# A change to a kernel

A Trainium2 kernel in raw Bass. Each change is traced through the code before it is run; then its result is given, and at the end why.

## The inputs

From the reference program:

~~~python
D_MODEL = 1024
BATCH = 1
SEQ = 1024
DEPTH = 1
DEC_BATCH = 8
DEC_SEQ = 4
PAST_LEN = 1024
PAGE_SIZE = 128
HEAD_DIM = 64
NSA_HEADS = 8
NSA_GROUPS = 2
NSA_HPG = NSA_HEADS // NSA_GROUPS
RET_HEADS = 4
RET_DK = 64
RET_DV = 64
MEM_HEADS = 4
N_MEM = 256
CMP_BLK = 32
CMP_STRIDE = 16
CMP_HID = 256
SLC_BLK = 64
N_SEL = 16
WINDOW = 512
Q_BLK = 128
RET_CHUNK = 128
N_EXPERTS = 32
TOP_K = 4
D_FF = 1024
SWIGLU_LIMIT = 7.0
SWIGLU_ALPHA = 1.702
MOE_BLK = 128
EPS = 1e-6
NEG = -1e30
BIG = 1e9
ROPE_BASE = 10000.0
SLC_RATIO = SLC_BLK // CMP_STRIDE
CMP_OVL = CMP_BLK // CMP_STRIDE - 1
NSA_Q_COLS = NSA_HEADS * HEAD_DIM
NSA_KV_COLS = 2 * NSA_GROUPS * HEAD_DIM
NSA_GATE_COLS = 3 * NSA_HEADS
RET_QK_COLS = RET_HEADS * RET_DK
RET_V_COLS = RET_HEADS * RET_DV
MEM_Q_COLS = MEM_HEADS * HEAD_DIM
SPLIT_SIZES = (NSA_Q_COLS, NSA_KV_COLS, NSA_KV_COLS, NSA_KV_COLS, NSA_GATE_COLS,
               RET_QK_COLS, RET_QK_COLS, RET_V_COLS, RET_V_COLS, MEM_Q_COLS)
~~~

The reference program's inputs, by name, type and shape:

~~~text
x_prompt: float32 [1, 1024, 1024]
x_sample: float32 [8, 4, 1024]
mem_prompt: float32 [1, 256, 1024]
cache_cmp_kv: float32 [1, 80, 128, 2, 2, 64]
cache_slc_kv: float32 [1, 80, 128, 2, 2, 64]
cache_win_kv: float32 [1, 8, 512, 2, 2, 64]
state_ret: float32 [1, 8, 4, 64, 64]
cache_mem_kv: float32 [1, 8, 256, 2, 4, 64]
page_table: int32 [8, 8]
norm1_g: float32 [1, 1024]
w_in: float32 [1, 1024, 2584]
q_norm_g: float32 [1, 64]
k_norm_cmp_g: float32 [1, 64]
k_norm_slc_g: float32 [1, 64]
k_norm_win_g: float32 [1, 64]
cmp_pe_k: float32 [1, 32, 64]
cmp_w1_k: float32 [1, 2048, 256]
cmp_w2_k: float32 [1, 256, 64]
cmp_pe_v: float32 [1, 32, 64]
cmp_w1_v: float32 [1, 2048, 256]
cmp_w2_v: float32 [1, 256, 64]
ret_norm_g: float32 [1, 64]
mem_norm_g: float32 [1, 1024]
w_mem_kv: float32 [1, 1024, 512]
mem_q_norm_g: float32 [1, 64]
mem_k_norm_g: float32 [1, 64]
w_out: float32 [1, 1024, 1024]
norm2_g: float32 [1, 1024]
w_router: float32 [1, 1024, 32]
b_router: float32 [1, 32]
w_up: float32 [1, 32, 1024, 2048]
b_up: float32 [1, 32, 2048]
w_down: float32 [1, 32, 1024, 1024]
b_down: float32 [1, 32, 1024]
~~~

## The kernel

This version passes the check below. Parts that the changes do not touch are left out, as marked.

~~~python
import concourse.bass as bass
from concourse import mybir
from contextlib import ExitStack
ALU = mybir.AluOpType
ACT = mybir.ActivationFunctionType
AX = mybir.AxisListType
F32 = mybir.dt.float32
BF16 = mybir.dt.bfloat16
I32 = mybir.dt.int32
P = 128
D = 1024
KC = D // P
S = 1024
PT = S // P
DB, QS = 8, 4
SR = DB * QS
T = S + SR
NT = PT + 1
HD = 64
G, HPG = 2, 4
# ... lines 21 to 23 left out
CQ, CKC, CKS, CKW, CGT, CRQ, CRK, CRV, CRG, CMQ = 0, 512, 768, 1024, 1280, 1304, 1560, 1816, 2072, 2328
EPS = 1e-6
NEG = -1e30
NCMP = 63
HID = 256
PAGES, PAGE = 8, 128
POOL_PAGES = (1, 4, 7)
# ... lines 31 to 93 left out
    nm = np.full((P, 2, SR), NEG)
    for half in range(2):
# ... lines 96 to 103 left out
    rs = np.zeros((P, 2, P)); rs[tok, 0, p] = 1; rs[16 + tok, 1, p] = 1
# ... lines 105 to 112 left out
    at, packed = {}, []
    tab["part"] = p.astype(f)[:, None]
    tab["quarter"] = (p // 32).astype(f)[:, None]
    early = ("ident", "cos", "sin", "dmaskT", "xi", "zeta", "decay", "quarter", "part", "expert", "blk")
# ... lines 117 to 134 left out
def bc(ap, n):
    return ap.unsqueeze(2).broadcast_to([ap.shape[0], ap.shape[1], n])
# ... lines 137 to 140 left out
        for pg in pages:
# ... lines 142 to 153 left out
def phase_project(nc, k):
    i, o, at, C = k.i, k.o, k.at, k.C
    NA = NT + MT
    REST = (IN - 2048) // 4
    SL = [(0, 512), (512, 512), (1024, 512), (1536, 512), (2048, 368), (2416, 168)]
    slices = lambda t: SL if t < NT else [(0, 512)] if t < NA - 1 else [(0, 256), (256, 256)]
    zs = lambda t: 6 * min(t, NT) + max(t - NT, 0) + (t == NA)
    pg = lambda t: 4 * min(t, NT) + max(t - NT, 0)
    with ExitStack() as ctx:
        sb = lambda n, s, d=F32: ctx.enter_context(nc.sbuf_tensor(n, s, d))
        ps = lambda n, s, d=F32: ctx.enter_context(nc.psum_tensor(n, s, d))
        sem = k.sem
# ... lines 166 to 188 left out
        s_w = [sem(f"w_in_loaded{n}") for n in range(len(SL) + 1)]
        s_w0 = [sem(f"w_in_rows_loaded{j}") for j in range(4)]
        s_x = sem("x_loaded")
# ... lines 192 to 195 left out
        s_pt, s_ptev = sem("post_transposed"), sem("post_evicted")
# ... lines 197 to 206 left out
        steps = lambda t, n: [n] if t < NT else [1, 2, 3, 4, 5] if n == 0 else []
# ... lines 208 to 211 left out
            def load_x(t):
                if t >= 1:
                    sp.wait_ge(s_xs, t)
                sp.dma_start(xb[:rows(t), :], xsrc(t)).then_inc(s_x, 16)
# ... lines 216 to 519 left out
            def link(ins):
                n_dc[0] += 1
                ins.then_inc(s_dc, 1)
                dve.wait_ge(s_dc, n_dc[0])
# ... lines 524 to 614 left out
def phase_compress(nc, k):
    i, o, at, C, B = k.i, k.o, k.at, k.C, k.B
# ... lines 617 to 619 left out
    with ExitStack() as ctx:
        sb = lambda n, s, d=F32: ctx.enter_context(nc.sbuf_tensor(n, s, d))
        ps = lambda n, s, d=F32: ctx.enter_context(nc.psum_tensor(n, s, d))
        sem = k.sem
# ... lines 624 to 637 left out
        st = of_v[:, 3072:4096].rearrange("p (i b d) -> p i b d", i=2, b=DB)
# ... lines 639 to 643 left out
        tp = [ps(f"ctp{j}", [P, 4, P]) for j in range(3)]
# ... lines 645 to 647 left out
        s_w = [k.s_key_w, sem("value_weights_loaded")]
        s_s, s_x, s_xo = sem("cmp_small_loaded"), k.s_pairs, k.s_pool_pairs
        s_xa = [None] + [sem(f"act_pairs_loaded{j}") for j in range(2)]
        s_t, s_te = sem("pairs_transposed"), [sem("pairs_evicted_dve"), sem("pairs_evicted_act")]
        s_b, s_be = sem("pe_bias_done"), sem("pe_bias_evicted")
        s_m, s_g = sem("hidden_done"), sem("gelu_done")
# ... lines 654 to 852 left out
            def link(ins):
                n_dc[0] += 1
                ins.then_inc(s_dc, 1)
                dve.wait_ge(s_dc, n_dc[0])
# ... lines 857 to 947 left out
def phase_prompt(nc, k):
    i, o, at, C, B = k.i, k.o, k.at, k.C, k.B
# ... lines 950 to 978 left out
    NPT, LAG = 4, 2
# ... lines 980 to 984 left out
    with ExitStack() as ctx:
        sb = lambda n, s, d=F32: ctx.enter_context(nc.sbuf_tensor(n, s, d))
        ps = lambda n, s, d=F32: ctx.enter_context(nc.psum_tensor(n, s, d))
        sem = k.sem
# ... lines 989 to 994 left out
        PTs = [spare[1][:, 512 * j:512 * j + 512] for j in range(NPT)]
        Pc = spare[2][:, 0:8 * NCMP].rearrange("p (h n) -> p h n", h=8)
        nm, den, rs = sb("neg_max", [P, 4, 4]), sb("den", [P, 4, 4]), sb("p_scale", [P, 4, 4])
# ... lines 998 to 1002 left out
        s_sc, s_nm, s_ex, s_p = sem("scores_done"), sem("neg_max_ready"), sem("exp_done"), sem("p_scaled")
        s_t, s_te = sem("p_transposed"), sem("pT_evicted")
        s_rt, s_re = sem("ret_transposed"), sem("ret_evicted")
        s_pv, s_o = sem("value_step_done"), sem("attn_out_copied")
# ... lines 1007 to 1144 left out
        def _(act):
            def exponentials(x):
# ... lines 1147 to 1154 left out
                if kind == "M":
                    if qt:
                        act.wait_ge(s_t, last_step[("M", qt - 1, 0)] + 1)
                    for h in range(4):
                        c0 = 512 * (h % 2) + 256 * (h // 2)
# ... lines 1160 to 1167 left out
                for g in range(G):
                    if wide(x) and g:
                        act.wait_ge(s_nm, ex_by[x])
                    src = sc[g][:, 0:w] if wide(x) else t[:, 512 * g:512 * g + w]
# ... lines 1172 to 1184 left out
            for t in range(NT):
                act.wait_ge(s_rt, t + 1)
                src = op[t % 2][:, 0:2 * P].rearrange("p (m x) -> p m x", m=2)[:, :, :rows(t)]
# ... lines 1188 to 1198 left out
        def _(dve):
            n_dc = [0]
            def link(ins):
                n_dc[0] += 1
                ins.then_inc(s_dc, 1)
                dve.wait_ge(s_dc, n_dc[0])
            def maxima(x):
                kind, qt, c = UNITS[x]
                t, r = sc[x % 2], x % 4
                dve.wait_ge(s_sc, ex_by[x] - wide(x))
                if x >= 4:
                    dve.wait_ge(s_ex, ex_by[x - 4])
                red = lambda out, src: nc.vector.tensor_reduce(out, src, AX.X, ALU.max, negate=True)
                if kind == "C":
                    s3 = t[:, 0:8 * NCMP].rearrange("p (h n) -> p h n", h=8)
                    link(red(cst[:, 0, :], s3))
                    if qt:
                        dve.wait_ge(s_t, last_step[("C", qt - 1, 0)] + 1)
                    ins = nc.vector.tensor_tensor(Pc[:], s3, bc(cst[:, 0, :], NCMP), ALU.add)
                elif kind == "M":
                    ins = red(nm[:, r, :].rearrange("p (i a) -> p a i", a=2), t[:].rearrange("p (a i n) -> p a i n", a=2, i=2))
                elif not wide(x):
                    ins = red(nm[:, r, 0:2], t[:].rearrange("p (g n) -> p g n", g=G)[:, :, 0:width(kind, qt)])
                else:
                    red(nm[:, r, 0:1], sc[0][:, 0:width(kind, qt)]).then_inc(s_nm, 1)
                    dve.wait_ge(s_sc, ex_by[x])
                    ins = red(nm[:, r, 1:2], sc[1][:, 0:width(kind, qt)])
                ins.then_inc(s_nm, 1)
            def scale(x):
                kind, qt, c = UNITS[x]
                r = x % 4
                dve.wait_ge(s_ex, ex_by[x])
                if kind == "C":
                    link(nc.vector.tensor_reduce(cst[:, 1, :], Pc[:], AX.X, ALU.add))
                    link(nc.vector.reciprocal(cst[:, 1, :], cst[:, 1, :]))
                    branch = k.gate[:, qt, :].rearrange("p (g c x) -> p c g x", g=G, x=3)[:, :, :, 0]
                    link(nc.vector.tensor_tensor(cst[:, 2, :].rearrange("p (c g) -> p c g", g=G),
                                                 cst[:, 1, :].rearrange("p (c g) -> p c g", g=G), branch, ALU.mult))
                    if qt == 0:
                        link(nc.vector.tensor_scalar(cst[:, 2, :], cst[:, 2, :], B[:, at["anycmp"]], None, ALU.mult))
                    ins = nc.vector.tensor_tensor(Pc[:], Pc[:], bc(cst[:, 2, :], NCMP), ALU.mult)
                elif kind == "M":
                    link(nc.vector.reciprocal(rs[:, r, :], den[:, r, :]))
                    ins = nc.vector.tensor_tensor(Pm[:], Pm[:], bc(rs[:, r, :], 256), ALU.mult)
                else:
                    link(nc.vector.reciprocal(rs[:, r, 0:G], den[:, r, 0:G]))
                    w, b = width(kind, qt), base(kind)
                    for g in range(G):
                        p = pbuf(qt, c)[:, g, b:b + w]
                        gt = (g * HPG + c) * 3 + (1 if kind == "L" else 2)
                        ins = nc.vector.tensor_scalar(p, p, rs[:, r, g:g + 1], k.gate[:, qt, gt:gt + 1], ALU.mult, ALU.mult)
                ins.then_inc(s_p, 1)
            def output(n):
                qt = n // 2
                q = slice(qt * P, qt * P + P)
                if n % 2 == 0:
                    dve.wait_ge(s_pv, last_step[("M", qt, 0)] + 1)
                    nc.vector.tensor_copy(k.mixT[:, 6:8, q], op[(qt + 1) % 2][:, 0:256].rearrange("p (i x) -> p i x", i=2)).then_inc(s_o, 1)
                else:
                    dve.wait_ge(s_pv, last_q[qt] + 1)
                    nc.vector.tensor_copy(k.mixT[:, 0:4, q], op[qt % 2][:].rearrange("p (c x) -> p c x", c=HPG)).then_inc(s_o, 1)
            ends = [e for qt in range(PT) for e in (last_step[("M", qt, 0)], last_q[qt])]
            nc.vector.tensor_copy(identb[:], C[:, at["ident"]])
# ... lines 1262 to 1266 left out
            nc.vector.tensor_copy(cmpb[:], B[:, at["cmpmask"]].rearrange("p (t n) -> p t n", t=PT)).then_inc(s_m, 1)
# ... lines 1268 to 1284 left out
def load_caches(eng, k, pool):
    for b in range(DB // 2):
        for pg in range(PAGES):
            if (pg in POOL_PAGES) != pool:
                continue
            n = b * PAGES + pg
            page = eng.value_load(k.pages[0:1, n:n + 1], min_val=0, max_val=k.i["cache_slc_kv"].shape[1] - 1)
            src = k.i["cache_slc_kv"][0, bass.ds(page, 1)].rearrange("o t k g d -> (o t) (k g d)")
            eng.dma_start(k.nat[:, b, pg, :], src).then_inc(k.s_cache_pool if pool else k.s_cache, 16)
# ... lines 1294 to 1313 stand in the diff
        ps = lambda n, s, d=F32: ctx.enter_context(nc.psum_tensor(n, s, d))
        sem = k.sem
        nat, natw = k.nat, k.natw
        flat = lambda t: t.rearrange("p t x -> p (t x)")
        nat_m = [flat(t)[:, n * 1024:n * 1024 + 1024].rearrange("p (m x) -> p m x", m=MT) for t in (k.rg[:], k.oret[:]) for n in range(2)]
        nat_m += [t[:, 0:S].rearrange("p (m x) -> p m x", m=MT) for t in (k.ksT, k.kwT)]
        nat_m += [flat(t)[:, 0:1024].rearrange("p (m x) -> p m x", m=MT) for t in (k.vs, k.vw)]
        kT = sb("cacheT", [P, 2, 4, 512])
        Qf = sb("Qf", [P, 2, P])
        Qm_all = k.qT[:, 0, 512:1024]
        Qm = lambda b, m: Qm_all[:, (2 * b + m) * 32:(2 * b + m + 1) * 32]
# ... lines 1325 to 1331 stand in the diff
        sS, sW, sN = ps("sS", [P, 1024]), ps("sW", [P, 512]), ps("sN", [P, 512])
        tp = [ps(f"stp{j}", [P, 4, P]) for j in range(3)]
        ob = ps("sob", [P, 512])
        s_z, s_q, s_mem = sem("queries_zeroed"), sem("queries_spread"), sem("memory_rows_loaded")
        s_t, s_te = sem("cache_transposed"), [sem("cacheT_evicted_dve"), sem("cacheT_evicted_act")]
        s_kb, s_n, s_h = sem("chunk_scored"), sem("new_and_cmp_scored"), sem("heads_summed")
        s_nm, s_ex, s_hp, s_sb = sem("s_neg_max"), sem("s_exp_done"), sem("cmp_normed"), sem("s_scores_read")
        s_p, s_pm, s_pt, s_pe = sem("s_p_scaled"), sem("mem_p_scaled"), sem("s_p_transposed"), [sem("s_pT_dve"), sem("s_pT_act")]
# ... lines 1340 to 1380 stand in the diff
            four = range(4)
            def turn(ch):
                st, j = CHUNKS[ch]
                if ch == 0:
                    pe.wait_ge(k.s_cache, 16 * NB * (len(sp_pages) + 1))
                    pe.wait_ge(k.s_cache_pool, 16 * NB * len(POOL_PAGES))
                if ch == 3:
# ... lines 1388 to 1396 stand in the diff
                    for m in four:
                        if st == 2:
                            src = nat_m[2 * u + j][:, m % 2, (m // 2) * P:(m // 2 + 1) * P]
                        else:
                            src = nat[:, u, 4 * j + m, 0:P] if j < 2 else natw[:, u, m, 0:P]
                        mm = nc.tensor.transpose(tp[n % 3][:, m, :], src, ident)
                    mm.then_inc(s_t, 1)
            def score(ch):
                st, j = CHUNKS[ch]
                for e in range(2):
                    pe.wait_ge(s_te[e], evicted(4 * ch + 4, e))
# ... lines 1408 to 1417 left out
                mm.then_inc(s_kb, 1)
            def new_rows(st):
# ... lines 1420 to 1422 left out
                nc.tensor.matmul(sN[:, 0:SR], Qf[:, st, :], k.ksT[:, S:T], start=True, stop=True)
                nc.tensor.matmul(sN[:, SR:2 * SR], Qf[:, st, :], k.kwT[:, S:T], start=True, stop=True)
                nc.tensor.matmul(sN[:, 128:152], B[:SR, at["rowsel"]][:, st * P:st * P + P], k.gate[:SR, PT, :],
                                 start=True, stop=True).then_inc(s_n, 1)
            def sum_heads(st):
# ... lines 1428 to 1458 stand in the diff
                mm.then_inc(s_pv, 1)
            def turn_out(st):
                pe.wait_ge(s_og, 1 if st == 0 else 3)
                nc.tensor.transpose(sW[:, 0:P], og, ident).then_inc(s_ot, 1)
# ... lines 1463 to 1478 left out
            values(0)
            pe.wait_ge(s_sb, 1)
            new_rows(1)
            pe.wait_ge(s_pm, 1)
            for m in range(2):
# ... lines 1484 to 1490 stand in the diff
                        mm = nc.tensor.matmul(ob[32 * x:32 * x + 32, 256 * y:256 * y + 256], PTs[:, 0, m * P + 32 * x:m * P + 32 * x + 32],
                                              nat_m[2 * x + y][:, m, 256:512], start=m == 0, stop=m == 1)
            mm.then_inc(s_pv, 1)
            turn(5)
            pe.wait_ge(s_og, 2)
            pe.wait_ge(s_mix, 1)
            for n in range(4):
                mm = nc.tensor.transpose(sW[:, n * P:n * P + P], om[:, n * P:n * P + P], ident)
# ... lines 1499 to 1508 stand in the diff
            turn_p(1)
            values(1)
            turn_out(1)
        def evict_keys(eng, copy, ch, e):
            for u in range(4):
                n = 4 * ch + u
                if turned_by[n] != e:
                    continue
                eng.wait_ge(s_t, n + 1)
                if ch >= 2:
                    eng.wait_ge(s_kb, ch - 1)
                copy(kT[:, ch % 2, u, :], tp[n % 3][:].rearrange("p a b -> p (a b)")).then_inc(s_te[e], 1)
        @block.scalar
        def _(act):
# ... lines 1523 to 1547 stand in the diff
            def link(ins):
                n_dc[0] += 1
                ins.then_inc(s_dc, 1)
                dve.wait_ge(s_dc, n_dc[0])
            mx = lambda out, src: nc.vector.tensor_reduce(out, src, AX.X, ALU.max, negate=True)
            def cmp_softmax(st):
# ... lines 1554 to 1556 left out
                mx(nm[:, st, 0:1], sN[:, 64:64 + NCMP]).then_inc(s_nm, 1)
                link(nc.vector.tensor_reduce(gr[:, st, :], gm[:].rearrange("p (h x) -> p x h", x=3), AX.X, ALU.add))
                dve.wait_ge(s_ex, 1 if st == 0 else 5)
                link(nc.vector.reciprocal(rs[:, st, 0:1], den[:, st, 0:1]))
                nc.vector.tensor_scalar(Pr[:, CM:], Pr[:, CM:], rs[:, st, 0:1], None, ALU.mult).then_inc(s_hp, 1)
            def select_blocks(st):
# ... lines 1563 to 1565 left out
                link(nc.vector.tensor_reduce(ps14, imp[:, 4:60].rearrange("p (j r) -> p j r", r=4), AX.X, ALU.add))
                link(nc.vector.tensor_tensor(ps14, ps14, imp[:, 8:64].rearrange("p (j r) -> p j r", r=4)[:, :, 0], ALU.add))
                link(nc.vector.tensor_reduce(sel[:, 0, 14:15], ps14, AX.X, ALU.min))
                link(nc.vector.tensor_scalar(eq, ps14, sel[:, 0, 14:15], None, ALU.is_equal))
# ... lines 1570 to 1601 stand in the diff
                    h = slice(64 * g, 64 * g + 64)
                    src = sW[h, 0:P].rearrange("p (b y c q) -> p b y c q", b=NB, y=2, q=QS)[:, :, g]
                    dst = k.mixT[h, 0:4, S + 16 * st:S + 16 * st + 16].rearrange("p c (b q) -> p b c q", q=QS)
                    last = nc.vector.tensor_copy(dst, src)
                last.then_inc(s_mix, 1)
# ... lines 1607 to 1609 left out
            for st in range(2):
                for g in range(G):
                    h = slice(64 * g, 64 * g + 64)
                    src = k.qT[h, :, S + 16 * st:S + 16 * st + 16].rearrange("p c (b q) -> p b c q", q=QS)
                    dst = Qf[h, st, :].rearrange("p (b y c q) -> p b y c q", b=NB, y=2, q=QS)[:, :, g]
                    nc.vector.tensor_copy(dst, src)
            for a in range(2):
                h = slice(64 * a, 64 * a + 64)
                for m in range(2):
                    for y in range(2):
                        dst = Qm_all[h].rearrange("p (x y m r) -> p x y m r", x=4, y=2, m=2)[:, :, y, m, 16 * y + (2 * m + a) * QS:16 * y + (2 * m + a + 1) * QS]
                        src = k.mqT[h, m, S:T].rearrange("p (x y q) -> p x y q", y=2, q=QS)[:, :, y]
                        last = nc.vector.tensor_copy(dst, src)
            last.then_inc(s_q, 1)
            cmp_softmax(0)
            evict_keys(dve, nc.vector.tensor_copy, 0, 0)
# ... lines 1626 to 1643 stand in the diff
            nc.vector.tensor_copy(om, ob[:]).then_inc(s_og, 1)
            evict_keys(dve, nc.vector.tensor_copy, 5, 0)
            dve.wait_ge(s_ot, 2)
            for a in range(2):
                h = slice(64 * a, 64 * a + 64)
                for m in range(2):
                    for y in range(2):
                        c0 = (2 * y + m) * P
                        src = sW[h, c0:c0 + P].rearrange("p (x y h q) -> p x y h q", x=4, y=2, q=QS)[:, :, y, 2 * m + a]
                        last = nc.vector.tensor_copy(k.mixT[h, 6 + m, S:T].rearrange("p (x y q) -> p x y q", y=2, q=QS)[:, :, y], src)
# ... lines 1654 to 1663 stand in the diff
def phase_moe(nc, k):
    i, at, C, B = k.i, k.at, k.C, k.B
    with ExitStack() as ctx:
        sb = lambda n, s, d=F32: ctx.enter_context(nc.sbuf_tensor(n, s, d))
        ps = lambda n, s, d=F32: ctx.enter_context(nc.psum_tensor(n, s, d))
        sem = k.sem
        w = k.w_out
        nat = k.nat[:].rearrange("p b s x -> p (b s x)")
        natw = k.natw[:].rearrange("p b m x -> p (b m x)")
        mix = k.mixT[:].rearrange("p c t -> p (c t)")
        wr = sb("w_router", [P, KC, NE])
        g2, br = k.qT[:, 0, 0:D], k.qT[:, 1, 0:NE]
        gain = k.qT[:, 3, 0:D]
# ... lines 1677 to 1683 stand in the diff
        ss, eps = sb("ss_e", [P, 4 * NT]), sb("eps_e", [P, 1])
        ebase, ones, gT = sb("expert_base", [P, NE]), sb("ones_r", [P, P]), sb("gain_T", [P, KC])
# ... lines 1686 to 1691 left out
        dest, pair_s, dest_s = sb("dest", [P, PT, TOPK], I32), sb("token_gate_s", [P, 2]), sb("dest_s", [P, 1], I32)
        mine, bigger, hot32, number = sb("own_key", [NE, 2]), sb("bigger", [NE, NE]), sb("place_hot", [NE, NE]), sb("expert_number", [NE, P])
# ... lines 1694 to 1700 stand in the diff
        idx_n, gate_n, bu_n = sb("row_index_cur", [P, 4, 8], I32), sb("gates_cur", [P, 2, 8]), sb("b_up_cur", [P, 4, 16])
        xg = sb("x_rows", [P, NG, 256])
        ysb = natw[:, 0:NG * 256].rearrange("p (a x) -> p a x", a=NG)
        wide = lambda ap: ap.rearrange("p (b n) -> p b n", b=2)
        gl, ln, sg, gm = (wide(home[:, 0:2 * CAP]) for home in (natw[:, NG * 256:2 * D], x2[1], x2[1][:, 2 * CAP:], h[1]))
# ... lines 1706 to 1712 left out
        ones_e, nb, inc, st, over, cap = (row(n) for n in range(6))
# ... lines 1714 to 1717 left out
        tp = [ps(f"etp{j}", [P, 4, P]) for j in range(2)]
        rp, rk = ps("erp", [P, 512]), ps("rankp", [P, 512])
# ... lines 1720 to 1726 stand in the diff
                                      sem("logits_ready"))
        s_st = [sem(f"x2_h_stored{j}") for j in range(2)]
# ... lines 1729 to 1751 left out
        by_quarter = lambda ap: ap.rearrange("p (c b j) -> p b c j", b=4, c=KC)
        parts = lambda ap: ap.rearrange("p (b c j) -> p b c j", b=4, c=KC)
        blocks = lambda ap: ap.rearrange("p (c b j) -> p c b j", b=4, j=32)
        half = lambda ap, n: ap.rearrange("p (b y x) -> p y b x", b=4, y=2)[:, n]
# ... lines 1756 to 1762 stand in the diff
        LAST = NE - 1
        small = k.rT[:].rearrange("p a b -> p (a b)")
        last_slots, last_f, last_idx = small[:, 256:258], small[:, 260:265], k.tok[:, 0:5]
        last_bias = hT_e[:].rearrange("p c n -> p (c n)")[0:1, 0:D]
# ... lines 1767 to 1776 left out
        def need(eng, semaphore, value, absorb=False):
            if isinstance(value, int) and value <= 0:
                return
            eng.wait_ge(semaphore, value)
            if absorb and not isinstance(value, int):
                eng.sem_inc(s_carry, 1)
        def overflow(eng, body, first=None, after=None):
            eng.wait_ge(s_ov, 1)
# ... lines 1785 to 1798 left out
        def load_first_slots(eng, e, quads):
            src = k.slot_dram[bass.ds(e, 1), 0:P, 0:1].rearrange("o (a j) w -> (o j) a w", j=32)
            with nc.allow_non_contiguous_dma(reason="one list, small"):
                for q in quads:
                    eng.dma_start(slots0[32 * q:32 * q + 32, :].unsqueeze(2), src).then_inc(s_i0, 16)
        def load_slots(eng, h):
            eng.dma_start(got[:, h], k.slot_dram[16 * h:16 * h + 16, 0:256, :].rearrange("e (a i) w -> e a (i w)", i=32)).then_inc(s_il, 16)
        @block.sync
        def _(sp):
# ... lines 1808 to 1810 left out
            def load_x(t):
                if t >= 2:
                    sp.wait_ge(s_x2, 2 * t - 2)
                if t < PT:
                    sp.dma_start(x[t % 2], xsrc(t)).then_inc(s_x[t % 2], 16)
                else:
                    for b in range(4):
                        sp.dma_start(x[t % 2][32 * b:32 * b + 32, 0:256].rearrange("p (c j) -> p c j", j=32),
                                     x_sample[b]).then_inc(s_x[t % 2], 16)
            def load_up(e, q):
                for h in range(2):
                    sp.dma_start(U[q][:, h], pick(wu[:, :, :, h, q, :], e)).then_inc(s_u[q], 16)
# ... lines 1823 to 1830 stand in the diff
            for y in range(2):
                for c in range(4):
                    sp.dma_start(wr[32 * c:32 * c + 32, y::2, :], wv[y, c]).then_inc(s_g, 16)
# ... lines 1834 to 1856 left out
            last = ordered_expert(sp, LAST)
            sp.dma_start(last_slots, k.slot_dram[bass.ds(last, 1), 0:P, :].rearrange("o p w -> (o p) w")).then_inc(s_ls, 16)
            sp.dma_start(last_bias, i["b_down"][0][bass.ds(last, 1), :]).then_inc(s_ls, 16)
# ... lines 1860 to 1948 left out
        def _(pe):
            ident = C[:, at["ident"]]
            def out(t, n):
# ... lines 1952 to 1958 stand in the diff
                mm.then_inc(s_o, 1)
            def out_sample(n, chunks):
# ... lines 1961 to 1969 left out
            def turn(t):
                for y in range(2):
# ... lines 1972 to 1974 left out
                    for b in range(4):
                        c0 = (2 * b + y) * P
                        mm = nc.tensor.transpose(tp[y][:, b, :], x2[t % 2][:, c0:c0 + P], ident)
                    mm.then_inc(s_t, 1)
            def turn_sample(y):
                pe.wait_ge(s_x2, 2 * PT + 1 + y)
                pe.wait_ge(s_te, 2 * PT - 1 + y)
                nc.tensor.transpose(tp[y][:, 0, :], x2[0][:, y * P:y * P + P], ident).then_inc(s_t, 1)
# ... lines 1983 to 2002 left out
            def ranks(t):
# ... lines 2004 to 2008 left out
                nc.tensor.matmul(rk[:R, 0:NE], B[:, at["before"]][:, :R], M[:, t, :], start=False, stop=True).then_inc(s_rk, 1)
# ... lines 2010 to 2062 left out
            def expert(n, N):
# ... lines 2064 to 2074 left out
                if isinstance(n, int) and n == LAST:
# ... lines 2076 to 2079 left out
                    for half_of in range(2):
                        c0 = slice(512 * half_of, 512 * half_of + 512)
# ... lines 2082 to 2104 left out
        def _(act):
# ... lines 2106 to 2111 left out
            def root(t):
                act.wait_ge(s_ms, t + 1)
                nc.scalar.activation(ss[:, 2 * NT + t:2 * NT + t + 1], ss[:, NT + t:NT + t + 1], ACT.Sqrt,
                                     scale=1.0 / D, bias=eps[:]).then_inc(s_rt, 1)
# ... lines 2116 to 2203 left out
        def _(dve):
# ... lines 2205 to 2207 left out
            def link(ins):
                n_dc[0] += 1
                ins.then_inc(s_dc, 1)
                dve.wait_ge(s_dc, n_dc[0])
# ... lines 2212 to 2453 left out
            for n in range(2):
                c0 = slice(512 * n, 512 * n + 512)
# ... lines 2456 to 2471 left out
def program(nc, i, o, at):
    k = Ctx()
    k.i, k.o = i, o
    with ExitStack() as ctx:
        taken = []
        def sem(name):
            taken.append(nc.alloc_semaphore(name))
            return taken[-1]
# ... lines 2480 to 2483 left out
        k.sem = sem
        k.at = {n: slice(a, a + w) for n, (a, w) in at.items()}
# ... lines 2486 to 2488 left out
        sb = lambda n, s, d=F32: ctx.enter_context(nc.sbuf_tensor(n, s, d))
# ... lines 2490 to 2494 left out
        k.early = sb("w_up0", [P, 2, KC, 512])
        with ExitStack() as att:
            sb = lambda n, s, d=F32: att.enter_context(nc.sbuf_tensor(n, s, d))
            k.qT = sb("qT", [P, 4, T])
            shared = k.early[:].rearrange("p h k n -> p (h k n)")
# ... lines 2500 to 2504 left out
            rg_oret = sb("rg_oret", [P, 2 * NT * 256])
# ... lines 2506 to 2510 left out
            k.pages = sb("pages", [1, DB * PAGES], I32)
# ... lines 2512 to 2521 left out
            with ExitStack() as early:
                k.w_in = early.enter_context(nc.sbuf_tensor("w_in", [P, KC, IN], F32))
# ... lines 2524 to 2533 left out
            k.mixT = sb("mixT", [P, KC, T])
            recycle()
# ... lines 2536 to 2546 stand in the diff
                k.rg_oret = rg_oret
                phase_moe(nc, k)
_INS = ['x_prompt', 'x_sample', 'mem_prompt', 'cache_cmp_kv', 'cache_slc_kv', 'cache_win_kv', 'state_ret',
# ... lines 2550 to 2563 left out
    (tables_a, tables_b), at, tokens, slots = shape_tables()
# ... lines 2565 to 2577 left out
~~~

## The check

Each version is built for the chip and then run in the instruction-level simulator with its race detector on. The run must end, and the outputs must be finite and agree with the reference within bounds. A version can fail by a data race, a semaphore race, a deadlock, NaN or inf, wrong values, a read of memory that it has not written, or a refusal by the build. The simulator fills memory that was never written with NaN and refuses most reads of bytes that still belong to an earlier tile.

## Change 1, to the kernel above

~~~diff
--- before.py
+++ after.py
@@ -1294,20 +1294,19 @@
         if not pool:
             w = k.i["cache_win_kv"][0, b].rearrange("(m p) k g d -> p m (k g d)", p=P)
             eng.dma_start(k.natw[:, b], w).then_inc(k.s_cache, 16)
-def load_w_out(sp, k, half):
+def load_w_out(eng, k, half):
     wv = k.i["w_out"][0]
     c0 = slice(half * 512, half * 512 + 512)
-    for c in range(4):
-        for g in range(G):
-            r0 = (4 * g + c) * HD
-            sp.dma_start(k.w_out[half][64 * g:64 * g + 64, c, :], wv[r0:r0 + HD, c0]).then_inc(k.s_w_out[half], 16)
-    sp.dma_start(k.w_out[half][:, 4:8, :], wv[512:1024, c0].rearrange("(c p) n -> p c n", p=P)).then_inc(k.s_w_out[half], 16)
+    for g in range(G):
+        heads = wv[4 * HD * g:4 * HD * (g + 1), c0].rearrange("(c r) n -> r c n", r=HD)
+        eng.dma_start(k.w_out[half][64 * g:64 * g + 64, 0:4, :], heads).then_inc(k.s_w_out[half], 16)
+    eng.dma_start(k.w_out[half][:, 4:8, :], wv[512:1024, c0].rearrange("(c p) n -> p c n", p=P)).then_inc(k.s_w_out[half], 16)
 def phase_sample(nc, k):
     i, o, at, C, B = k.i, k.o, k.at, k.C, k.B
     NB = DB // 2
     SL, NS, WN, NW, CM = 0, 1024, 1056, 1568, 1600
-    CHUNKS = [(0, 0), (0, 1), (0, 2), (2, 0), (2, 1), (1, 0), (1, 1), (1, 2)]
-    turned_by = [1 if CHUNKS[n // 4][0] == 2 else n % 2 for n in range(4 * len(CHUNKS))]
+    CHUNKS = [(0, 0), (0, 1), (0, 2), (2, 0), (2, 1), (1, 2), (1, 0), (1, 1)]
+    turned_by = [1 if CHUNKS[n // 4][0] == 2 or n // 4 == 7 else n % 2 for n in range(4 * len(CHUNKS))]
     evicted = lambda n, e: sum(by == e for by in turned_by[:n])
     with ExitStack() as ctx:
         sb = lambda n, s, d=F32: ctx.enter_context(nc.sbuf_tensor(n, s, d))
@@ -1325,7 +1324,7 @@
         Pr, Pm = sb("Pr", [P, CM + NCMP]), sb("Pm", [P, 256])
         og, om = Pr[:, 0:P], Pr[:, 512:1024]
         PTs = k.qT[:, :, 0:512]
-        imp = sb("imp", [P, 72])
+        imp, nmh = sb("imp", [P, 72]), sb("half_neg_max", [P, 2])
         sel, pen = sb("sel", [P, 2, 16]), sb("pen", [P, 16])
         nm, den, rs = sb("nm_s", [P, 3, 3]), sb("den_s", [P, 3, 3]), sb("rs_s", [P, 3, 3])
         gr, gm = sb("gate_rows", [P, 2, 3]), sb("gate_all", [P, 24])
@@ -1340,41 +1339,47 @@
         s_pv, s_og, s_ot, s_mix = sem("s_values_done"), sem("s_values_copied"), sem("s_out_transposed"), sem("s_mix_written")
         s_dc = sem("sample_dve_chain")
         block = ctx.enter_context(nc.Block())
-        def load_half(eng, c0, pages, semaphore):
+        SP_HALF, POOL_HALF = ((0, 2), (4, 6)), ((1, 3), (5, 7))
+        s_keys_w, s_vals_w = (sem(f"window_{name}_loaded") for name in ("keys", "values"))
+        def load_half(eng, c0, pages, loaded):
             for b in range(NB):
                 for pg in pages:
                     n = (NB + b) * PAGES + pg
                     page = eng.value_load(k.pages[0:1, n:n + 1], min_val=0, max_val=i["cache_slc_kv"].shape[1] - 1)
                     src = i["cache_slc_kv"][0, bass.ds(page, 1)].rearrange("o t k g d -> (o t) (k g d)")
-                    eng.dma_start(nat[:, b, pg, c0:c0 + P], src[:, c0:c0 + P]).then_inc(semaphore[b], 16)
+                    eng.dma_start(nat[:, b, pg, c0:c0 + P], src[:, c0:c0 + P]).then_inc(loaded(b), 16)
         def load_window_half(eng, c0, semaphore):
             for b in range(NB):
                 w = i["cache_win_kv"][0, NB + b].rearrange("(m p) k g d -> p m (k g d)", p=P)
-                eng.dma_start(natw[:, b, :, c0:c0 + P], w[:, :, c0:c0 + P]).then_inc(semaphore[b], 16)
+                eng.dma_start(natw[:, b, :, c0:c0 + P], w[:, :, c0:c0 + P]).then_inc(semaphore, 16)
         sp_pages = [pg for pg in range(PAGES) if pg not in POOL_PAGES]
         @block.sync
         def _(sp):
             mem = i["cache_mem_kv"][0].rearrange("b (m p) k h d -> p b m (k h d)", p=P)
             for b in range(DB):
                 sp.dma_start(nat_m[b], mem[:, b]).then_inc(s_mem, 16)
+            for m in range(2):
+                sp.wait_ge(s_t, 4 * m + 4)
+                load_half(sp, 0, SP_HALF[m], lambda b: k.s_keys[b])
             sp.wait_ge(s_t, 12)
-            load_half(sp, 0, sp_pages, k.s_keys)
-            load_window_half(sp, 0, k.s_keys)
+            load_window_half(sp, 0, s_keys_w)
             sp.wait_ge(s_pv, 1)
-            load_half(sp, P, sp_pages, k.s_vals)
-            load_window_half(sp, P, k.s_vals)
+            for m in range(2):
+                load_half(sp, P, SP_HALF[m], lambda b: k.s_vals)
             sp.wait_ge(s_pv, 2)
-            load_w_out(sp, k, 0)
-            sp.wait_ge(s_pv, 3)
             load_w_out(sp, k, 1)
+            for t in range(2):
+                sp.dma_start(k.x_early[t], i["x_prompt"][0, t * P:(t + 1) * P, :]).then_inc(k.s_x[t], 16)
         @block.gpsimd
         def _(pool):
             nc.gpsimd.memset(Qf[:], 0.0)
             nc.gpsimd.memset(Qm_all, 0.0).then_inc(s_z, 1)
-            pool.wait_ge(s_t, 12)
-            load_half(pool, 0, POOL_PAGES, k.s_keys_pool)
+            for m in range(2):
+                pool.wait_ge(s_t, 4 * m + 4)
+                load_half(pool, 0, POOL_HALF[m], lambda b: k.s_keys_pool[b])
             pool.wait_ge(s_pv, 1)
-            load_half(pool, P, POOL_PAGES, k.s_vals_pool)
+            for m in range(2):
+                load_half(pool, P, POOL_HALF[m], lambda b: k.s_vals_pool)
         @block.tensor
         def _(pe):
             ident = C[:, at["ident"]]
@@ -1388,9 +1393,11 @@
                     pe.wait_ge(s_mem, 16 * DB)
                 for u in four:
                     n = 4 * ch + u
-                    if ch == 5:
-                        pe.wait_ge(k.s_keys[u], 16 * (len(sp_pages) + 1))
-                        pe.wait_ge(k.s_keys_pool[u], 16 * len(POOL_PAGES))
+                    if ch == 5 and u == 0:
+                        pe.wait_ge(s_keys_w, 16 * NB)
+                    if ch == 6:
+                        pe.wait_ge(k.s_keys[u], 64)
+                        pe.wait_ge(k.s_keys_pool[u], 64)
                     if n >= 3:
                         for e in range(2):
                             pe.wait_ge(s_te[e], evicted(n - 2, e))
@@ -1428,31 +1435,42 @@
                 pe.wait_ge(s_hp, st + 1)
                 nc.tensor.matmul(sN[:, 192:192 + NCMP], B[:, at["headsum"]], Pr[:, CM:], start=True, stop=True).then_inc(s_h, 1)
             def turn_p(st):
-                pe.wait_ge(s_p, st + 1)
-                for j in range(3):
-                    c0 = (SL, SL + 512, WN)[j]
+                pe.wait_ge(s_p, 3 * st + 1)
+                for m in four:
+                    mm = nc.tensor.transpose(tp[2][:, m, :], Pr[:, WN + m * P:WN + m * P + P], ident)
+                mm.then_inc(s_pt, 1)
+                nc.tensor.transpose(tp[0][:SR, 0, :], Pr[:, NW:NW + SR], ident)
+                nc.tensor.transpose(tp[0][:NCMP, 1, :], Pr[:, CM:], ident).then_inc(s_pt, 1)
+                for j in range(2):
+                    pe.wait_ge(s_p, 3 * st + 2 + j)
+                    if j == 1:
+                        pe.wait_ge(s_pe[0], 4 * st + 1)
                     for m in four:
-                        mm = nc.tensor.transpose(tp[j][:, m, :], Pr[:, c0 + m * P:c0 + m * P + P], ident)
+                        mm = nc.tensor.transpose(tp[1 + j][:, m, :], Pr[:, (4 * j + m) * P:(4 * j + m + 1) * P], ident)
                     mm.then_inc(s_pt, 1)
-                pe.wait_ge(s_pe[0], 4 * st + 1)
-                nc.tensor.transpose(tp[0][:SR, 0, :], Pr[:, NS:NS + SR], ident)
-                nc.tensor.transpose(tp[0][:SR, 1, :], Pr[:, NW:NW + SR], ident)
-                nc.tensor.transpose(tp[0][:NCMP, 2, :], Pr[:, CM:], ident).then_inc(s_pt, 1)
+                pe.wait_ge(s_pe[0], 4 * st + 2)
+                nc.tensor.transpose(tp[0][:SR, 0, :], Pr[:, NS:NS + SR], ident).then_inc(s_pt, 1)
             def values(st):
-                pe.wait_ge(s_pe[0], 4 * st + 3)
-                pe.wait_ge(s_pe[1], st + 1)
                 if st == 0:
                     pe.wait_ge(s_ex, 4)
                 else:
                     pe.wait_ge(s_og, 2)
-                    for b in four:
-                        pe.wait_ge(k.s_vals[b], 16 * (len(sp_pages) + 1))
-                        pe.wait_ge(k.s_vals_pool[b], 16 * len(POOL_PAGES))
-                steps = [(PTs[:, pg // 4, (pg % 4) * P:(pg % 4 + 1) * P], lambda b, pg=pg: nat[:, b, pg, P:2 * P]) for pg in range(PAGES)]
-                steps += [(PTs[:, 2, m * P:(m + 1) * P], lambda b, m=m: natw[:, b, m, P:2 * P]) for m in four]
-                steps += [(PTs[:SR, 3, 0:P], lambda b: k.vs[:SR, PT, :]), (PTs[:SR, 3, P:2 * P], lambda b: k.vw[:SR, PT, :]),
-                          (PTs[:NCMP, 3, 2 * P:3 * P], lambda b: k.vc[:, NB * st + b, :])]
+                steps = [(PTs[:, 2, m * P:(m + 1) * P], lambda b, m=m: natw[:, b, m, P:2 * P]) for m in four]
+                steps += [(PTs[:SR, 3, P:2 * P], lambda b: k.vw[:SR, PT, :]), (PTs[:NCMP, 3, 2 * P:3 * P], lambda b: k.vc[:, NB * st + b, :])]
+                steps += [(PTs[:, pg // 4, (pg % 4) * P:(pg % 4 + 1) * P], lambda b, pg=pg: nat[:, b, pg, P:2 * P]) for pg in range(PAGES)]
+                steps += [(PTs[:SR, 3, 0:P], lambda b: k.vs[:SR, PT, :])]
                 for n, (pT, v) in enumerate(steps):
+                    if n == 0:
+                        pe.wait_ge(s_pe[0], 4 * st + 2)
+                        if st == 1:
+                            pe.wait_ge(s_vals_w, 16 * NB)
+                    if n == 6:
+                        pe.wait_ge(s_pe[1], st + 1)
+                        if st == 1:
+                            pe.wait_ge(k.s_vals, 64 * NB)
+                            pe.wait_ge(k.s_vals_pool, 64 * NB)
+                    if n in (10, 14):
+                        pe.wait_ge(s_pe[0], 4 * st + (3 if n == 10 else 4))
                     for b in four:
                         mm = nc.tensor.matmul(ob[32 * b:32 * b + 32, 0:P], pT[:, 32 * b:32 * b + 32], v(b),
                                               start=n == 0, stop=n == len(steps) - 1)
@@ -1484,7 +1502,7 @@
                 mm = nc.tensor.transpose(tp[1][:, m, :], Pm[:, m * P:m * P + P], ident)
             mm.then_inc(s_pt, 1)
             turn_out(0)
-            pe.wait_ge(s_pe[0], 4)
+            pe.wait_ge(s_pm, 2)
             for y in range(2):
                 for m in range(2):
                     for x in four:
@@ -1499,10 +1517,10 @@
             mm.then_inc(s_ot, 1)
             sum_heads(1)
             turn(6)
+            pe.wait_ge(s_mix, 2)
             score(5)
             turn(7)
             score(6)
-            pe.wait_ge(s_mix, 2)
             score(7)
             for e in range(2):
                 pe.wait_ge(s_te[e], evicted(32, e))
@@ -1523,25 +1541,31 @@
             def exponential(out, src, bias, total, n):
                 act.wait_ge(s_nm, n)
                 nc.scalar.activation(out, src, ACT.Exp, bias=bias, accum_out=total).then_inc(s_ex, 1)
-            def softmax(st, n):
-                for j, (a, b) in enumerate(((SL, WN), (WN, CM))):
-                    exponential(Pr[:, a:b], Pr[:, a:b], nm[:, st, 1 + j:2 + j], den[:, st, 1 + j:2 + j], n + j)
-            def turned_p(st, n):
-                act.wait_ge(s_pt, n)
-                nc.scalar.copy(PTs[:, 1, :], tp[1][:].rearrange("p a b -> p (a b)")).then_inc(s_pe[1], 1)
+            def window_softmax(st, n):
+                exponential(Pr[:, WN:CM], Pr[:, WN:CM], nm[:, st, 2:3], den[:, st, 2:3], n)
+            def selected_softmax(st, n):
+                exponential(Pr[:, SL:WN], Pr[:, SL:WN], nm[:, st, 1:2], den[:, st, 1:2], n)
+            def turned_p(st):
+                act.wait_ge(s_pt, 6 * st + 3)
+                nc.scalar.copy(PTs[:, 0, :], tp[1][:].rearrange("p a b -> p (a b)")).then_inc(s_pe[1], 1)
             exponential(Pr[:, CM:], sN[:, 64:64 + NCMP], nm[:, 0, 0:1], den[:, 0, 0:1], 1)
-            for ch in range(4):
+            for ch in range(5):
                 evict_keys(act, nc.scalar.copy, ch, 1)
-            softmax(0, 2)
-            evict_keys(act, nc.scalar.copy, 4, 1)
+            window_softmax(0, 3)
+            selected_softmax(0, 2)
             exponential(Pm[:], ob[:, 0:256], nm[:, 2, 0:1], den[:, 2, 0:1], 4)
-            turned_p(0, 2)
-            act.wait_ge(s_pt, 4)
+            turned_p(0)
+            act.wait_ge(s_pt, 5)
+            act.wait_ge(s_pv, 1)
+            load_window_half(act, P, s_vals_w)
             exponential(Pr[:, CM:], sN[:, 64:64 + NCMP], nm[:, 1, 0:1], den[:, 1, 0:1], 5)
+            act.wait_ge(s_pv, 2)
+            load_w_out(act, k, 0)
             for ch in range(5, 8):
                 evict_keys(act, nc.scalar.copy, ch, 1)
-            softmax(1, 6)
-            turned_p(1, 7)
+            window_softmax(1, 6)
+            selected_softmax(1, 7)
+            turned_p(1)
         @block.vector
         def _(dve):
             n_dc = [0]
@@ -1570,32 +1594,45 @@
                 link(nc.vector.tensor_tensor(eq, eq, B[:, at["blockidx"]], ALU.mult))
                 link(nc.vector.tensor_reduce(sel[:, 1, 14:15], eq, AX.X, ALU.max))
                 link(nc.vector.tensor_scalar(pen[:, 1:15], B[:, at["blockidx"]], sel[:, 1, 14:15], NEG, ALU.is_equal, ALU.mult))
-            def maxima(st):
-                dve.wait_ge(s_kb, 3 if st == 0 else 8)
+            def window_maxima(st):
+                dve.wait_ge(s_kb, 3 if st == 0 else 6)
                 nmk = B[:, at["newmask"]][:, st * SR:(st + 1) * SR]
-                nc.vector.tensor_tensor(Pr[:, SL:NS].rearrange("p (j x) -> p j x", x=64), sS[:].rearrange("p (j x) -> p j x", x=64),
-                                        bc(pen[:], 64), ALU.add)
-                link(nc.vector.tensor_tensor(Pr[:, NS:WN], sN[:, 0:SR], nmk, ALU.add))
-                mx(nm[:, st, 1:2], Pr[:, SL:WN]).then_inc(s_nm, 1)
                 nc.vector.tensor_tensor(Pr[:, WN:NW], sW[:], B[:, at["oldwin"]], ALU.add)
                 link(nc.vector.tensor_tensor(Pr[:, NW:CM], sN[:, SR:2 * SR], nmk, ALU.add))
                 mx(nm[:, st, 2:3], Pr[:, WN:CM]).then_inc(s_nm, 1)
-                if st == 0:
-                    nc.vector.tensor_copy(rs[:, st, 0:1], gr[:, st, 0:1]).then_inc(s_sb, 1)
-            def scale(st):
-                dve.wait_ge(s_ex, 3 if st == 0 else 7)
-                link(nc.vector.reciprocal(rs[:, st, 1:3], den[:, st, 1:3]))
-                nc.vector.tensor_scalar(Pr[:, SL:WN], Pr[:, SL:WN], rs[:, st, 1:2], gr[:, st, 1:2], ALU.mult, ALU.mult)
+            def selected_maxima(st):
+                nmk = B[:, at["newmask"]][:, st * SR:(st + 1) * SR]
+                nc.vector.tensor_tensor(Pr[:, NS:WN], sN[:, 0:SR], nmk, ALU.add)
+                for j in range(2):
+                    dve.wait_ge(s_kb, j + (1 if st == 0 else 7))
+                    a = SL + 512 * j
+                    link(nc.vector.tensor_tensor(Pr[:, a:a + 512].rearrange("p (j x) -> p j x", x=64),
+                                                 sS[:, 512 * j:512 * j + 512].rearrange("p (j x) -> p j x", x=64),
+                                                 bc(pen[:, 8 * j:8 * j + 8], 64), ALU.add))
+                    last = mx(nmh[:, j:j + 1], Pr[:, a:a + 512 + SR * j])
+                link(last)
+                nc.vector.tensor_tensor(nm[:, st, 1:2], nmh[:, 0:1], nmh[:, 1:2], ALU.min).then_inc(s_nm, 1)
+            def scale_window(st):
+                dve.wait_ge(s_ex, 2 if st == 0 else 6)
+                link(nc.vector.reciprocal(rs[:, st, 2:3], den[:, st, 2:3]))
                 nc.vector.tensor_scalar(Pr[:, WN:CM], Pr[:, WN:CM], rs[:, st, 2:3], gr[:, st, 2:3], ALU.mult, ALU.mult)
                 nc.vector.tensor_scalar(Pr[:, CM:], Pr[:, CM:], gr[:, st, 0:1], None, ALU.mult).then_inc(s_p, 1)
-            def turned_p(st):
-                n = 5 * st
-                for j in (0, 2):
-                    dve.wait_ge(s_pt, n + j + 1)
-                    nc.vector.tensor_copy(PTs[:, j, :], tp[j][:].rearrange("p a b -> p (a b)")).then_inc(s_pe[0], 1)
-                dve.wait_ge(s_pt, n + 4)
-                nc.vector.tensor_copy(PTs[:SR, 3, 0:2 * P], tp[0][:SR, 0:2, :].rearrange("p a b -> p (a b)"))
-                nc.vector.tensor_copy(PTs[:NCMP, 3, 2 * P:3 * P], tp[0][:NCMP, 2, :]).then_inc(s_pe[0], 1)
+            def scale_selected(st):
+                dve.wait_ge(s_ex, 3 if st == 0 else 7)
+                link(nc.vector.reciprocal(rs[:, st, 1:2], den[:, st, 1:2]))
+                for a, b in ((SL, SL + 512), (SL + 512, WN)):
+                    nc.vector.tensor_scalar(Pr[:, a:b], Pr[:, a:b], rs[:, st, 1:2], gr[:, st, 1:2], ALU.mult, ALU.mult).then_inc(s_p, 1)
+            def turned_window(st):
+                dve.wait_ge(s_pt, 6 * st + 1)
+                nc.vector.tensor_copy(PTs[:, 2, :], tp[2][:].rearrange("p a b -> p (a b)")).then_inc(s_pe[0], 1)
+                dve.wait_ge(s_pt, 6 * st + 2)
+                nc.vector.tensor_copy(PTs[:SR, 3, P:2 * P], tp[0][:SR, 0, :])
+                nc.vector.tensor_copy(PTs[:NCMP, 3, 2 * P:3 * P], tp[0][:NCMP, 1, :]).then_inc(s_pe[0], 1)
+            def turned_selected(st):
+                dve.wait_ge(s_pt, 6 * st + 4)
+                nc.vector.tensor_copy(PTs[:, 1, :], tp[2][:].rearrange("p a b -> p (a b)")).then_inc(s_pe[0], 1)
+                dve.wait_ge(s_pt, 6 * st + 5)
+                nc.vector.tensor_copy(PTs[:SR, 3, 0:P], tp[0][:SR, 0, :]).then_inc(s_pe[0], 1)
             def mix(st):
                 dve.wait_ge(s_ot, 1 if st == 0 else 3)
                 for g in range(G):
@@ -1626,18 +1663,22 @@
             select_blocks(0)
             evict_keys(dve, nc.vector.tensor_copy, 1, 0)
             evict_keys(dve, nc.vector.tensor_copy, 2, 0)
-            maxima(0)
-            scale(0)
+            selected_maxima(0)
+            window_maxima(0)
+            nc.vector.tensor_copy(rs[:, 0, 0:1], gr[:, 0, 0:1]).then_inc(s_sb, 1)
+            scale_window(0)
+            scale_selected(0)
             dve.wait_ge(s_kb, 5)
             mx(nm[:, 2, 0:1], ob[:, 0:256]).then_inc(s_nm, 1)
-            turned_p(0)
+            turned_window(0)
+            turned_selected(0)
             dve.wait_ge(s_ex, 4)
             link(nc.vector.reciprocal(rs[:, 2, 0:1], den[:, 2, 0:1]))
             nc.vector.tensor_scalar(Pm[:], Pm[:], rs[:, 2, 0:1], None, ALU.mult).then_inc(s_pm, 1)
             dve.wait_ge(s_pv, 1)
             nc.vector.tensor_copy(og, ob[:, 0:P]).then_inc(s_og, 1)
-            dve.wait_ge(s_pt, 5)
-            nc.vector.tensor_copy(PTs[:, 0, 0:2 * P], tp[1][:, 0:2, :].rearrange("p a b -> p (a b)")).then_inc(s_pe[0], 1)
+            dve.wait_ge(s_pt, 6)
+            nc.vector.tensor_copy(PTs[:, 0, 0:2 * P], tp[1][:, 0:2, :].rearrange("p a b -> p (a b)")).then_inc(s_pm, 1)
             cmp_softmax(1)
             mix(0)
             dve.wait_ge(s_pv, 2)
@@ -1654,10 +1695,12 @@
             last.then_inc(s_mix, 1)
             select_blocks(1)
             evict_keys(dve, nc.vector.tensor_copy, 6, 0)
-            evict_keys(dve, nc.vector.tensor_copy, 7, 0)
-            maxima(1)
-            scale(1)
-            turned_p(1)
+            window_maxima(1)
+            selected_maxima(1)
+            scale_window(1)
+            turned_window(1)
+            scale_selected(1)
+            turned_selected(1)
             dve.wait_ge(s_pv, 3)
             nc.vector.tensor_copy(og, ob[:, 0:P]).then_inc(s_og, 1)
             mix(1)
@@ -1677,7 +1720,7 @@
         braw = k.qT[:, 1, NE:NE + 6 * P].rearrange("p (m x) -> p m x", m=6)
         before_me = k.qT[:, 2, 0:(NT + 1) * NE].rearrange("p (t e) -> p t e", t=NT + 1)
         rep = k.qT[:, 2, 512:1024].rearrange("p (q n) -> p q n", q=4)
-        x = [natw[:, D * j:D * j + D] for j in range(2)]
+        x = k.x_early
         x2 = [natw[:, 2 * D + D * j:2 * D + D * j + D] for j in range(2)]
         h = [sb(f"h{j}", [P, D]) for j in range(2)]
         hT_e = sb("hT_e", [P, KC, P])
@@ -1694,7 +1737,7 @@
         far, firstf, first = sb("first_far_behind", [P, NE]), sb("first_f", [P, 2]), sb("first_expert", [P, 1], I32)
         spare = sb("table_trigger", [P, 3])
         slots0 = sb("first_slots", [P, 4])
-        U = [k.early[:], nat.rearrange("p (h c n) -> p h c n", h=2, c=KC)]
+        U = [nat.rearrange("p (h c n) -> p h c n", h=2, c=KC), k.early[:]]
         Dn = mix[:, 0:8 * D].rearrange("p (q c n) -> p q c n", q=2, c=4)
         got, turned = sb("slot_rows", [P, 2, 32, 2]), sb("slot_columns", [P, 2, 2, 32])
         idx, gate = sb("row_index", [P, 8 * NE], I32), k.rT[:].rearrange("p a b -> p (a b)")[:, 0:8 * NE]
@@ -1720,7 +1763,7 @@
         up = [op[0][j][:].rearrange("p (h n) -> p h n", h=2) for j in range(2)]
         dn = [op[1][j] for j in range(2)]
         spread = tp[0][:].rearrange("p a b -> p (a b)")
-        s_w, s_g, s_x = k.s_w_out, sem("e_small_loaded"), [sem(f"xr_loaded{j}") for j in range(2)]
+        s_w, s_g, s_x = k.s_w_out, sem("e_small_loaded"), k.s_x
         s_o, s_x2, s_ss, s_ms, s_rt, s_h = (sem("e_projected"), sem("x2_ready"), sem("e_squares"), sem("e_mean_square"),
                                             sem("e_root"), sem("h_ready"))
         s_t, s_te, s_ted, s_r, s_l = (sem("x2_transposed"), sem("e_hT_ready"), sem("e_hT_ready_dve"), sem("e_routed"),
@@ -1756,7 +1799,7 @@
         h_quarters = k.h_dram.rearrange("r (b x) -> (r b) x", b=4)
         acc_quarters = k.acc_dram.rearrange("r (b x) -> (r b) x", b=4)
         slots = k.slot_dram.rearrange("e r w -> (e r) w")
-        flat = [k.early[:].rearrange("p a b n -> p (a b n)"), nat, mix]
+        flat = [nat, k.early[:].rearrange("p a b n -> p (a b n)"), mix]
         tiles = [t[:, D * j:D * j + D] for t in flat[0:2] for j in range(8)]
         summed, natural = tiles[0:PT] + [k.qT[:, 2, 0:D]], tiles[PT:2 * PT] + [h[0][:]]
         ORDER = [PT] + list(range(PT))
@@ -1823,8 +1866,6 @@
             def load_down(e):
                 for q in range(2):
                     sp.dma_start(Dn[:, q], pick(wd[:, :, q, :, :], e)).then_inc(s_wd[q], 16)
-            load_x(0)
-            load_x(1)
             sp.dma_start(g2, i["norm2_g"].broadcast_to([P, D])).then_inc(s_g, 16)
             sp.dma_start(br, i["b_router"].broadcast_to([P, NE])).then_inc(s_g, 16)
             wv = i["w_router"][0].rearrange("(y c b j) n -> y c j b n", y=2, c=4, b=4)
@@ -1952,7 +1993,7 @@
                 if t >= 2:
                     pe.wait_ge(s_x2, 2 * t - 3 + n)
                 if t == 0:
-                    pe.wait_ge(s_w[n], 16 * 9)
+                    pe.wait_ge(s_w[n], 16 * 3)
                 for c in range(KC):
                     mm = nc.tensor.matmul(op[t % 2][n][:], k.mixT[:, c, t * P:t * P + P], w[n][:, c, :],
                                           start=(c == 0), stop=(c == KC - 1))
@@ -2536,11 +2577,12 @@
             with ExitStack() as dec:
                 k.nat = dec.enter_context(nc.sbuf_tensor("cache_rows", [P, DB // 2, PAGES, 256], F32))
                 k.natw = dec.enter_context(nc.sbuf_tensor("window_rows", [P, DB // 2, 4, 256], F32))
-                k.s_u0 = sem("first_up_piece_loaded")
                 k.s_cache, k.s_cache_pool = sem("caches_loaded"), sem("pool_caches_loaded")
-                k.s_keys, k.s_vals = [sem(f"keys_loaded{b}") for b in range(DB // 2)], [sem(f"values_loaded{b}") for b in range(DB // 2)]
-                k.s_keys_pool, k.s_vals_pool = [sem(f"pool_keys_loaded{b}") for b in range(DB // 2)], [sem(f"pool_values_loaded{b}") for b in range(DB // 2)]
-                k.w_out = [t[:, 0:4096].rearrange("p (c n) -> p c n", c=KC) for t in (rg_oret[:], k.nat[:].rearrange("p b s x -> p (b s x)"))]
+                k.s_keys, k.s_vals = [sem(f"keys_loaded{b}") for b in range(DB // 2)], sem("values_loaded")
+                k.s_keys_pool, k.s_vals_pool = [sem(f"pool_keys_loaded{b}") for b in range(DB // 2)], sem("pool_values_loaded")
+                k.w_out = [t[:, 0:4096].rearrange("p (c n) -> p c n", c=KC) for t in (rg_oret[:], shared)]
+                k.x_early = [shared[:, 4096 + D * j:4096 + D * j + D] for j in range(2)]
+                k.s_x = [sem(f"xr_loaded{j}") for j in range(2)]
                 k.s_w_out = [sem(f"w_out_loaded{j}") for j in range(2)]
                 phase_prompt(nc, k)
                 phase_sample(nc, k)
~~~

### Trace

1. Hunks in diff order.
- `load_w_out`: 3 DMAs per half instead of 9, any engine.
- `CHUNKS`, `turned_by`: window chunk of stage 1 becomes chunk 5; chunk 7 is all ACT.
- `nmh`: new SBUF `[P, 2]`.
- Loads: page halves split between SP and Pool; new `s_keys_w`, `s_vals_w`; `w_out[1]` and two x tiles after `s_pv` 2.
- PE: `turn` waits; `turn_p`, `values` reordered; memory values wait on `s_pm` 2; `s_mix` 2 moved up.
- ACT: softmax split, chunk 4 evicted earlier, DMAs added.
- DVE: maxima, scale and turned copies split.
- MoE: `x` in `k.x_early`, `U` and `flat` swapped, `s_x = k.s_x`, `16 * 3`.
- `program`: `k.w_out[1]` and `k.x_early` in `shared`; `s_u0` dropped.

2. Is the merged `w_out` load the same data? Before, partition 64g+r, column block c took row (4g+c)*64+r. Now `wv[256g:256g+256]` viewed `"(c r) n -> r c n"` gives row 256g+64c+r, which is equal. Two DMAs plus one give 48, the `16 * 3` of the wait. Partitions stay in dim 0 of the destination.

3. Do the key reloads wait for their readers? `s_t` rises once per u, so 4, 8 and 12 mean chunks 0, 1 and 2 are turned. Pages (0,2) and (1,3) load after 4, pages (4,6) and (5,7) after 8, the window after 12; these are the pages the chunks read. Only columns 0:P are written, so `values(0)` in P:2P is untouched. Each `s_keys[b]` gets 2+2 DMAs, 64, the value waited; Pool's likewise. `s_keys_w` gets 4*16 = `16 * NB`. Every wait asks for the full total, so partial DMA counts cannot meet it.

4. Value reloads: SP issues 2 trips * 4 batches * 2 pages = 16 DMAs, 256 = `64 * NB`; Pool the same; ACT's window 64. All start after `s_pv` 1, when `values(0)` has finished. Counts agree.

5. Eviction and chunk order. `turned_by` makes n = 12..19 and 28..31 ACT; 20..27 alternate. `turn(7)` at n = 31 waits `evicted(29, 1)`, which includes n = 28. ACT evicts n = 28 only after `s_kb` 6, which `score(5)` supplies, and PE runs `score(5)` before `turn(7)`. DVE's `evict_keys(…, 6, 0)` needs `s_kb` 5, already given by `score(4)`. Before it DVE needs `s_ot` 2 and `sum_heads(1)`, both ahead of `turn(6)` on PE. No cycle. Slots: n waits for n-3 and all before it, so `tp[n % 3]` is free of the earlier key turns.

6. `score(5)` now writes window scores, read from `sW`. `sW` held the output transposes; `pe.wait_ge(s_mix, 2)` stands before `score(5)`, and `s_mix` 2 comes after DVE's last memory read of `sW`. That overwrite is ordered. `sS` for chunks 6 and 7 follows `new_rows(1)`, which waited `s_sb` 1, now raised after both maxima of stage 0.

7. Can ACT's earlier eviction of chunk 4 hang? The PE lines from 1463 are left out. In the passing code `turn_p(0)` needed `turned_p(0)` on DVE, which followed `dve.wait_ge(s_kb, 5)`. So `score(4)` had to precede the end of `turn_p(0)`; its own eviction waits cover chunk 4. The visible dependency closes without a cycle.

8. Softmax counts. `s_nm`: cmp 1, selected 2, window 3, memory 4, cmp 5, window 6, selected 7. ACT asks 1, 3, 2, 4, 5, 6, 7, each for the proper producer. `s_ex`: cmp 1, window 2, selected 3, memory 4, cmp 5, 6, 7; `scale_window` waits 2/6 and `scale_selected` 3/7. Correct.

9. `selected_maxima`, trip 0: a = 0, `pen[:, 0:8]`, max of `Pr[:, 0:512]`. Trip 1: a = 512, `pen[:, 8:16]`, max of 512:1056, ending at WN with new rows. The results are negated maxima, so `ALU.min` is the right join. Both reads of fresh `Pr` follow a `link`, and `link(last)` guards `nmh`; the Trainium skill warns that a DRAIN does not make a same-engine read-after-write safe, and these links supply the semaphore. `s_kb` 7 and 8 match chunks 6 and 7.

10. `turn_p`: `s_pt` is 1 window, 2 NW/CM, 3 pages 0-3, 4 pages 4-7, 5 NS, 6 memory; stage 1 gives 7..11. The copies wait 6st+1, +2, +3, +4, +5. `s_p` is 3 per stage. `tp[2]` is rewritten after `s_pe[0]` 4st+1, `tp[0]` after 4st+2. `s_pe[0]` is 4 per stage because the memory copy moved to `s_pm`. So no bank is written while it is read.

11. `values`: steps 0-3 window, 4 NW, 5 CM, 6-13 pages, 14 NS. Waits at 0, 6, 10, 14 cover PTs[2] and [3], PTs[0], PTs[1] and NS. `start` only at n = 0, each b in its own quadrant of `ob`, so one `first_mm` does not clear another group's bits under the skill's PSUM zero-region rule. PTs[0] is overwritten in stage 1 by ACT after its `s_pv` 2 wait.

12. Does loading `w_out[1]` and x into `shared` at `s_pv` 2 hit live data? `shared` is `k.early` flattened, 8192 columns; 0:4096 and 4096:6144 are written. `values(1)` still reads `k.vs[:SR, PT, :]`, `k.vw[:SR, PT, :]` and `k.vc`. What `shared` holds is set in lines left out, 2500 to 2504 among them. Any such view inside the first 6144 columns would race; the printed lines do not show one. `rg_oret`, by contrast, is free after the memory values at `s_pv` 2.

13. MoE: `s_x` gets 16 each for tiles 0 and 1, and the removed `load_x(0)`, `load_x(1)` gave the same. Swapping `U` puts the first weights in `nat`, free after the sample block. `U[1]` covers `w_out[1]` in both versions, but now covers x as well; the waits before its load are left out. Swapping `flat` keeps it aligned with `U`. `k.s_u0` has no printed use.

14. Forecast: every printed count, bank and buffer order closes. The riskiest new access is the load into `shared` at `s_pv` 2; `sp.wait_ge(s_pv, 2)` closes it for the memory reads and only unseen carving could reopen it, as a data race. A pass is the more likely result.

Verdict before the run: it passes the check (chance of passing: 64 in 100).

### Result

The version passed the check. It also gave the right result on a Trainium2 chip.

## Why change 1 passed

A near version failed with a semaphore race:

~~~text
SemaphoreRace: PE (I-10125) waits for semaphore $107 pool_keys_loaded0 >= 32, which can be met by Pool (I-9336) (incremented it to 16), Pool (I-9350) (incremented it to 32) and also by Pool (I-9449) (incremented it to 48), Pool (I-9463) (incremented it to 64): on hardware the wait may pass after either.
~~~

From that version to this one:

~~~diff
--- before.py
+++ after.py
@@ -1396,7 +1396,7 @@
                     if ch == 5 and u == 0:
                         pe.wait_ge(s_keys_w, 16 * NB)
-                    if ch >= 6:
-                        pe.wait_ge(k.s_keys[u], 32 * (ch - 5))
-                        pe.wait_ge(k.s_keys_pool[u], 32 * (ch - 5))
+                    if ch == 6:
+                        pe.wait_ge(k.s_keys[u], 64)
+                        pe.wait_ge(k.s_keys_pool[u], 64)
                     if n >= 3:
                         for e in range(2):
~~~

The near version broke at the split key reload. `load_half` now runs twice for the keys on each engine, on Pool with `lambda b: k.s_keys_pool[b]`, so one semaphore per batch takes 2 trips × 2 pages = 4 DMAs, 64 in all. The page-half trips are gated only by `pool.wait_ge(s_t, 4 * m + 4)`; nothing orders the second trip's increments after PE's wait or after the first trip's increments.

The near version waited `32 * (ch - 5)`, that is 32 at chunk 6. Its message shows `pool_keys_loaded0` at 16 and 32 from I-9336 and I-9350, and at 48 and 64 from I-9449 and I-9463; the increments of either pair may meet `>= 32`. The DMA page gives the chip's reason: engines finish independently, each adding 1, so a later DMA's early increments can fill an earlier one's count.

Here `if ch == 6:` asks `64`, the full total, which needs every increment. Chunk 7 needs no wait, since `turn(7)` follows `turn(6)` on PE, which waited 64 for every `u`. `s_keys_w`, `s_vals_w`, `s_vals` and `s_vals_pool` are also awaited at their totals (64, 64, 256, 256). The deciding rule is in the message and the DMA page.

The trace in hindsight. The forecast was right. Step 3 decided it: each key semaphore gets 2+2 DMAs, and "Every wait asks for the full total", exactly what the near version lacked. Step 7 rested on left-out PE lines, arguing from the older wait order; step 12 left open what else lies in `shared`, and step 13 the waits before the `U[1]` load. The simulator pass settles those for the checker; the chip run gave the right result, which shows no conflict met in that run. Step 14 ranked the `shared` load as riskiest and passed over the half-load waits where the near version failed.

To carry over. When a load is split into parts that share one DMA semaphore, check that every wait asks for the total of all increments that can be in flight, that the increments it does not count are ordered after the wait or after those it counts, or that each part has its own semaphore.
